# A change to a kernel

A Trainium2 kernel in Tile for eight cores. Each change is traced through the code before it is run; then its result is given, and at the end why.

## The inputs

From the reference program:

~~~python
D_MODEL = 1024
BATCH = 1
SEQ = 1024
DEPTH = 1
HG_HEADS = 4
HG_DK = 128
HG_DV = 128
HG_CHUNK = 64
HG_QK_WIDTH = HG_HEADS * HG_DK
HG_V_WIDTH = HG_HEADS * HG_DV
ATT_Q_HEADS = 8
ATT_KV_HEADS = 2
ATT_GROUP = ATT_Q_HEADS // ATT_KV_HEADS
ATT_HEAD_DIM = 64
ATT_Q_WIDTH = ATT_Q_HEADS * ATT_HEAD_DIM
ATT_KV_WIDTH = ATT_KV_HEADS * ATT_HEAD_DIM
WINDOW = 128
ATT_BLOCK = 128
PROJ_SIZES = (HG_QK_WIDTH, HG_QK_WIDTH, HG_V_WIDTH, HG_V_WIDTH,
              ATT_Q_WIDTH, ATT_KV_WIDTH, ATT_KV_WIDTH, D_MODEL, D_MODEL)
PROJ_WIDTH = sum(PROJ_SIZES)
N_GROUPS = 4
EXPERTS_PER_GROUP = 8
N_EXPERTS = N_GROUPS * EXPERTS_PER_GROUP
TOP_K_IN_GROUP = 2
D_EXPERT = 512
MOE_BLOCK = 256
DN_ALPHA = (2.0 * DEPTH) ** 0.25
DN_BETA = (8.0 * DEPTH) ** -0.25
LN_EPS = 1e-5
RMS_EPS = 1e-6
NEG_INF = -1e30
kernel_name = "hybrid_hgrn2_swa_hiermoe_deepnorm"
_drawn_inputs = setup_float32
def setup_float32(seed: int = 0) -> dict:
    key = jax.random.key(0)
    ks = jax.random.split(key, 20)
    n = jax.random.normal
    f32 = jnp.float32
    L = DEPTH
    return {
        "x": n(ks[0], (BATCH, SEQ, D_MODEL), f32),
        "lb_logits": 0.1 * n(ks[1], (DEPTH + 1, HG_QK_WIDTH), f32),
        "w_in": n(ks[2], (L, D_MODEL, PROJ_WIDTH), f32) * D_MODEL ** -0.5,
        "hg_norm_w": 1.0 + 0.02 * n(ks[3], (L, HG_DV), f32),
        "sinks": 0.5 * n(ks[4], (L, ATT_Q_HEADS), f32),
        "w_branch_a": n(ks[5], (L, HG_V_WIDTH, D_MODEL), f32) * HG_V_WIDTH ** -0.5,
        "w_branch_b": n(ks[6], (L, ATT_Q_WIDTH, D_MODEL), f32) * ATT_Q_WIDTH ** -0.5,
        "w_out": n(ks[7], (L, D_MODEL, D_MODEL), f32) * (D_MODEL ** -0.5 * DN_BETA),
        "ln1_g": 1.0 + 0.02 * n(ks[8], (L, D_MODEL), f32),
        "ln1_b": 0.02 * n(ks[9], (L, D_MODEL), f32),
        "router_group_w": n(ks[10], (L, D_MODEL, N_GROUPS), f32) * D_MODEL ** -0.5,
        "router_group_b": 0.01 * n(ks[11], (L, N_GROUPS), f32),
        "router_expert_w": n(ks[12], (L, D_MODEL, N_EXPERTS), f32) * D_MODEL ** -0.5,
        "router_expert_b": 0.01 * n(ks[13], (L, N_EXPERTS), f32),
        "w_exp_gate": n(ks[14], (L, N_EXPERTS, D_MODEL, D_EXPERT), f32) * D_MODEL ** -0.5,
        "w_exp_up": n(ks[15], (L, N_EXPERTS, D_MODEL, D_EXPERT), f32) * D_MODEL ** -0.5,
        "w_exp_down": n(ks[16], (L, N_EXPERTS, D_EXPERT, D_MODEL), f32) * (D_EXPERT ** -0.5 * DN_BETA),
        "ln2_g": 1.0 + 0.02 * n(ks[17], (L, D_MODEL), f32),
        "ln2_b": 0.02 * n(ks[18], (L, D_MODEL), f32),
    }
def setup_float32(seed=0):
    import zlib
    import numpy as np
    out = dict(_drawn_inputs(seed))
    spreads = {}
    factors = {'lb_logits': 7.395,
     'hg_norm_w': 22.478,
     'sinks': 19.7,
     'router_group_b': 25.445,
     'router_expert_b': 5.706,
     'ln2_g': 8.265,
     'ln2_b': 8.349}
    for name, (base, spread) in spreads.items():
        noise = np.random.default_rng([zlib.crc32(name.encode()), seed]).standard_normal(out[name].shape)
        drawn = base * np.exp(spread * noise) if base else spread * noise
        out[name] = __import__('jax').numpy.asarray(drawn.astype(out[name].dtype))
    for name, factor in factors.items():
        out[name] = (out[name] * factor).astype(out[name].dtype)
    return out
def setup_inputs():
    return {k: jnp.asarray(v).astype(jnp.bfloat16) for k, v in setup_float32(0).items()}
~~~

## The kernel

This version passes the check below.

~~~python
import ml_dtypes
import numpy as np
import concourse.bass as bass
from concourse import mybir
ACT = mybir.ActivationFunctionType
ALU = mybir.AluOpType
AX = mybir.AxisListType
BF = mybir.dt.bfloat16
F32 = mybir.dt.float32
I32 = mybir.dt.int32
U32 = mybir.dt.uint32
U16 = mybir.dt.uint16
GROUP = [list(range(8))]
ALPHA = 2.0 ** 0.25
O_HQ, O_HF, O_HI, O_HG, O_AQ, O_AK, O_AV, O_GA = 0, 512, 1024, 1536, 2048, 2560, 2688, 2816
NEG = -1e30
CAP = 128
def input_shard_spec():
    e = ("core_a", "core_b", "hbm")
    return {
        "w_exp_gate": (None, e, None, None),
        "w_exp_up": (None, e, None, None),
        "w_exp_down": (None, e, None, None),
    }
def _constants():
    b16 = ml_dtypes.bfloat16
    t = np.arange(128)
    ident = np.eye(128)
    csuf = (t[:, None] > t[None, :]).astype(np.float64)
    before = (t[:, None] < t[None, :]).astype(np.float64)
    ones = np.ones((128, 128))
    iota = np.broadcast_to(t[None, :].astype(np.float64), (128, 128))
    small = np.concatenate([ident, csuf, before, ones, ones / 128.0, iota], 1)
    lev = np.zeros((8, 128, 128))
    msk = np.zeros((8, 128, 128))
    for i in range(7):
        m = 64 >> i
        for a in range(128):
            base = a // (2 * m) * 2 * m
            r = base + m - 1
            if a > r:
                lev[i, r + 1 : a + 1, a] = 1
                msk[i, base : base + m, a] = 1
            else:
                lev[i, a + 1 : r + 1, a] = 1
    lev[7] = t[:, None] <= t[None, :]
    msk[7] = ident
    lev = lev.transpose(1, 0, 2).reshape(128, 1024)
    msk = msk.transpose(1, 0, 2).reshape(128, 1024)
    dist = t[:, None] + 128 - np.arange(256)[None, :]
    ok = (dist >= 0) & (dist < 128)
    al = np.zeros((2, 4, 128, 2, 256))
    for f in range(2):
        for h in range(4):
            for j in range(2):
                s = 2.0 ** (-(2 * h + j + 1))
                v = ok if f else ok & (np.arange(256) >= 128)[None, :]
                al[f, h, :, j] = np.where(v, -s * dist, NEG)
    vc = np.zeros((128, 8, 4, 5))
    vc[..., 0] = t[:, None, None]
    vc[..., 1] = np.arange(8)[None, :, None]
    vc[..., 4] = 1.0
    flag = np.zeros((8, 128, 1), np.float32)
    flag[4:] = 1.0
    trash = (1024.0 + t)[:, None].astype(np.float32)
    return dict(
        small=small.astype(b16),
        lev=lev.astype(b16),
        msk=msk.astype(np.uint16),
        al=al.reshape(8, 128, 512).astype(b16),
        vc=vc.reshape(128, 160).astype(b16),
        flag=flag,
        trash=trash,
    )
def kernel(tc, ins, outs):
    nc = tc.nc
    V, S, P, T, SP = nc.vector, nc.scalar, nc.gpsimd, nc.tensor, nc.sync
    out = outs[0]
    K = {k: nc.inline_tensor(np.ascontiguousarray(v), name="cst_" + k) for k, v in _constants().items()}
    x = ins["x"][0]
    w_in = ins["w_in"][0]
    pid = nc.sync.partition_id()
    head = nc.sync.snap(pid % 4)
    half = nc.sync.snap(pid // 4)
    S.preload_act_table_set("natural_log_exp_and_others")
    def rows(ap):
        return ap.rearrange("(k p) f -> p k f", p=128)
    def tt(out, a, b, op, eng=None):
        (eng or V).tensor_tensor(out=out, in0=a, in1=b, op=op)
    def mm(o, l, r, start, stop):
        T.matmul(o, lhsT=l, rhs=r, start=start, stop=stop)
    with (
        tc.block(schedule_with_timeline_sim=True),
        tc.sbuf_pool(name="keep", bufs=1) as kp,
        tc.psum_pool(name="ps", bufs=1) as pp,
        tc.tile_pool(name="dr", bufs=1, space=bass.MemoryType.DRAM) as dp,
    ):
        def bank(dt=F32, tag="g"):
            return pp.tile([128, 512 if dt == F32 else 1024], dt, name="bank", tag="bank_" + tag, bufs=dict(g=2, h=3, l=2, t=1)[tag])
        small = kp.tile([128, 768], BF, name="small")
        SP.dma_start(out=small[:], in_=K["small"][:])
        ident, csuf, before = small[:, 0:128], small[:, 128:256], small[:, 256:384]
        ones, mean, iota = small[:, 384:512], small[:, 512:640], small[:, 640:768]
        wts = {}
        def expert_tiles(pool, es):
            for e in es:
                t = pool.tile([128, 3, 4096], BF, name=f"we{e}")
                expert_views(e, t, 0, 0)
        def expert_views(e, t, j0, i0):
            for i in range(i0, t.shape[1]):
                a = t[:, i, :].rearrange("p (a b) -> p a b", a=4 if j0 + i == 2 else 8)
                wts[e, j0 + i] = (t, i, a)
        def expert_loads(e, js=(0, 1, 2), after=None):
            for j in js:
                t, i, a = wts[e, j]
                if after is not None:
                    P.tensor_copy(out=t[0:1, i, 0:1], in_=after[0:1, 0:1])
                SP.dma_start(out=a, in_=rows(ins["w_exp_" + ("gate", "up", "down")[j]][0, e]))
        expert_tiles(kp, (0, 1))
        expert_views(2, kp.tile([128, 2, 4096], BF, name="we2"), 0, 0)
        x1d = dp.tile([1024, 1024], BF, name="x1d")
        part = dp.tile([1152, 1024], BF, name="part")
        wr = kp.tile([128, 8, 36], BF, name="wr")
        br = kp.tile([1, 36], BF, name="br")
        vc = kp.tile([128, 8, 4, 5], BF, name="vc")
        trash = kp.tile([128, 1], F32, name="trash")
        x1 = kp.tile([128, 1024], BF, name="x1")
        zero = kp.tile([128, 2, 512], BF, name="zero")
        eps = kp.tile([128, 2], F32, name="eps")
        V.memset(eps[:, 0:1], 1e-6)
        V.memset(eps[:, 1:2], 1e-5)
        lnp = kp.tile([128, 2, 1024], BF, name="lnp")
        def layer_norm(z, gb, o, pool):
            st = pool.tile([128, 2, 6], F32, name="st")
            mv = pool.tile([128, 2], F32, name="mv")
            rs = pool.tile([128, 1], F32, name="rs")
            for i in range(2):
                V.bn_stats(out=st[:, i, :], in_=z[:, i * 512 : (i + 1) * 512])
            V.bn_aggr(out=mv[:], in_=st[:].rearrange("p a b -> p (a b)"))
            S.activation(out=rs[:], in_=mv[:, 1:2], func=ACT.Ln, bias=eps[:, 1:2])
            S.activation(out=rs[:], in_=rs[:], func=ACT.Exp, scale=-0.5)
            n = pool.tile([128, 1024], BF, name="nrm")
            V.tensor_scalar(out=n[:], in0=z[:], scalar1=mv[:, 0:1], scalar2=rs[:], op0=ALU.subtract, op1=ALU.mult)
            tt(n[:], n[:], gb[:, 0, :], ALU.mult)
            tt(o, n[:], gb[:, 1, :], ALU.add)
        late = tc.sbuf_pool(name="late", bufs=1, side="right", reuse_waits="tile")
        with tc.sbuf_pool(name="own", bufs=1) as ow:
            orc = ow.tile([128, 8, 64], BF, name="orc")
            arc = ow.tile([128, 8, 64], BF, name="arc")
            grc = ow.tile([128, 8, 4, 64], BF, name="grc")
            wba = ow.tile([128, 4, 1024], BF, name="wba")
            wbb = ow.tile([128, 4, 1024], BF, name="wbb")
            wo = ow.tile([128, 8, 1024], BF, name="wo")
            xr = ow.tile([128, 1024], BF, name="xr")
            with tc.sbuf_pool(name="mix", bufs=1, side="right") as mx:
                lev = mx.tile([128, 1024], BF, name="lev")
                msk = mx.tile([128, 8, 128], U16, name="msk")
                SP.dma_start(out=lev[:], in_=K["lev"][:])
                xn = mx.tile([128, 5, 1024], BF, name="xn", tag="xnE")
                wA = mx.tile([128, 8, 320], BF, name="wA", tag="wAg")
                wB = mx.tile([128, 8, 512], BF, name="wB")
                wG = mx.tile([128, 8, 512], BF, name="wG")
                lbt = mx.tile([128, 2, 128], BF, name="lbt")
                alb = mx.tile([128, 2, 512], BF, name="alb")
                flag = mx.tile([128, 1], F32, name="flag")
                snk = mx.tile([128, 2], BF, name="snk")
                nw = mx.tile([128, 1], BF, name="nw")
                def col(o, n):
                    return rows(w_in[:, bass.ds(o, n)])
                SP.dma_start(out=xn[:, 0, :], in_=x[bass.ds(half * 512, 128), :])
                SP.dma_start(out=wA[:, :, 0:128], in_=col(O_HF + head * 128, 128))
                for c in range(1, 4):
                    SP.dma_start(out=xn[:, c, :], in_=x[bass.ds(half * 512 + c * 128, 128), :])
                for i in range(2):
                    SP.dma_start(
                        out=lbt[:, i, :],
                        in_=ins["lb_logits"][i, bass.ds(head * 128, 128)].partition_broadcast(128),
                    )
                SP.dma_start(out=wB[:, :, 0:128], in_=col(O_HQ + head * 128, 128))
                SP.dma_start(out=wA[:, :, 128:256], in_=col(O_HI + head * 128, 128))
                SP.dma_start(out=wA[:, :, 256:320], in_=col(O_AV + (head // 2) * 64, 64))
                SP.dma_start(out=msk[:], in_=K["msk"][:].rearrange("p (a b) -> p a b", a=8))
                SP.dma_start(out=wB[:, :, 256:384], in_=col(O_AQ + head * 128, 128))
                SP.dma_start(out=wB[:, :, 384:448], in_=col(O_AK + (head // 2) * 64, 64))
                SP.dma_start(out=wB[:, :, 448:512], in_=col(O_AK + (head // 2) * 64, 64))
                SP.dma_start(out=xn[:, 4, :], in_=x[bass.ds(half * 384, 128), :])
                SP.dma_start(out=alb[:, 0, :], in_=K["al"][bass.ds(pid, 1)].rearrange("a p f -> (a p) f"))
                SP.dma_start(out=alb[:, 1, :], in_=K["al"][bass.ds(head + 4, 1)].rearrange("a p f -> (a p) f"))
                SP.dma_start(out=snk[:], in_=ins["sinks"][0, bass.ds(head * 2, 2)].partition_broadcast(128))
                SP.dma_start(out=flag[:], in_=K["flag"][bass.ds(pid, 1)].rearrange("a p f -> (a p) f"))
                SP.dma_start(out=nw[:], in_=ins["hg_norm_w"][:].rearrange("a p -> p a"), allow_slow_non_contiguous=True)
                SP.dma_start(out=wB[:, :, 128:256], in_=col(O_HG + head * 128, 128))
                SP.dma_start(out=wG[:], in_=col(O_GA + head * 512, 512))
                SP.dma_start(out=wba[:], in_=rows(ins["w_branch_a"][0]))
                SP.dma_start(out=wbb[:], in_=rows(ins["w_branch_b"][0]))
                F4 = [128, 4, 128]
                xT = mx.tile([128, 8, 640], BF, name="xT")
                ef = mx.tile(F4, F32, name="ef", tag="ope", bufs=5)
                def transpose_x(c):
                    tp = bank(BF, "l")
                    for d in range(8):
                        T.transpose(tp[:, d * 128 : (d + 1) * 128], xn[:, c, d * 128 : (d + 1) * 128], ident)
                    o = xT[:, :, c * 128 : (c + 1) * 128]
                    i = tp[:].rearrange("p (a b) -> p a b", a=8)
                    V.tensor_copy(out=o[:, 0:4, :], in_=i[:, 0:4, :])
                    S.copy(o[:, 4:8, :], i[:, 4:8, :])
                pf = bank(F32, "h")
                for c in range(4):
                    transpose_x(c)
                    for d in range(8):
                        mm(pf[:, c * 128 : (c + 1) * 128], xT[:, d, c * 128 : (c + 1) * 128], wA[:, d, 0:128], d == 0, d == 7)
                S.activation(out=ef[:].rearrange("p a b -> p (a b)"), in_=pf[:], func=ACT.Exp, scale=-1.0)
                lb = mx.tile([128, 128], F32, name="lb")
                tt(lb[:], lbt[:, 1, :], lbt[:, 0, :], ALU.subtract)
                V.tensor_scalar(out=lb[:], in0=lb[:], scalar1=40.0, scalar2=None, op0=ALU.min)
                S.activation(out=lb[:], in_=lb[:], func=ACT.Exp)
                S.activation(out=lb[:], in_=lb[:], func=ACT.Ln, bias=1.0)
                S.activation(out=lb[:], in_=lb[:], func=ACT.Exp, scale=-1.0)
                V.tensor_scalar(out=ef[:], in0=ef[:], scalar1=1e18, scalar2=None, op0=ALU.min)
                le = mx.tile(F4, F32, name="le", tag="ope", bufs=5)
                lbb = lb[:].unsqueeze(1).to_broadcast(F4)
                a1 = mx.tile(F4, F32, name="a1", tag="ope", bufs=5)
                a2 = mx.tile(F4, F32, name="a2", tag="ope", bufs=5)
                hi = mx.tile(F4, BF, name="hi")
                lo = mx.tile(F4, BF, name="lo")
                kk = mx.tile(F4, BF, name="kk")
                S.activation(out=a1[:], in_=ef[:], func=ACT.Ln, bias=1.0)
                tt(le[:], ef[:], lbb, ALU.mult)
                S.activation(out=a2[:], in_=le[:], func=ACT.Ln, bias=1.0)
                tt(a2[:], a2[:], a1[:], ALU.subtract)
                V.tensor_copy(out=hi[:], in_=a2[:])
                tt(lo[:], a2[:], hi[:], ALU.subtract)
                S.activation(out=a1[:], in_=a1[:], func=ACT.Exp, scale=-1.0)
                tt(ef[:], ef[:], le[:], ALU.subtract)
                tt(kk[:], ef[:], a1[:], ALU.mult)
                def proj(o):
                    p = bank()
                    for d in range(8):
                        mm(p[:], o[:, d, :], xT[:, d, 0:512], d == 0, d == 7)
                    return p
                def sigmoid(p, o=None):
                    e = mx.tile([128, 512], F32, name="sge", tag="ope", bufs=5)
                    S.activation(out=e[:], in_=p[:], func=ACT.Exp, scale=-1.0)
                    V.tensor_scalar(out=e[:], in0=e[:], scalar1=1e18, scalar2=None, op0=ALU.min)
                    S.activation(out=e[:], in_=e[:], func=ACT.Ln, bias=1.0)
                    S.activation(out=e[:] if o is None else o, in_=e[:] if o is None else e[:].rearrange("p (a b) -> p a b", a=8), func=ACT.Exp, scale=-1.0)
                    return e
                pq = proj(wB[:, :, 0:128])
                eq = sigmoid(pq)
                qs = mx.tile([128, 512], BF, name="qs")
                tt(qs[:], pq[:], eq[:], ALU.mult)
                vt = mx.tile([128, 4, 192], BF, name="vt")
                for c in range(4):
                    pa = bank()
                    for d in range(8):
                        mm(pa[:, 0:192], xT[:, d, c * 128 : (c + 1) * 128], wA[:, d, 128:320], d == 0, d == 7)
                    S.copy(vt[:, c, :], pa[:, 0:192])
                pu = bank(F32, "h")
                mm(pu[:], csuf, hi[:].rearrange("p a b -> p (a b)"), True, False)
                mm(pu[:], csuf, lo[:].rearrange("p a b -> p (a b)"), False, True)
                ks = mx.tile(F4, BF, name="ks")
                S.activation(out=ks[:].rearrange("p a b -> p (a b)"), in_=pu[:], func=ACT.Exp)
                tt(ks[:], ks[:], kk[:], ALU.mult)
                E = mx.tile([128, 8, 4, 128], BF, name="E", tag="xnE")
                dec = mx.tile([128, 4], F32, name="dec")
                def decays(g):
                    for c in range(4):
                        pd = bank(F32, "h")
                        mm(pd[:], hi[:, c, :], lev[:, g * 512 : (g + 1) * 512], True, False)
                        mm(pd[:], lo[:, c, :], lev[:, g * 512 : (g + 1) * 512], False, True)
                        if g == 1:
                            S.activation(out=dec[:, c : c + 1], in_=pd[:, 511:512], func=ACT.Exp)
                        S.activation(
                            out=E[:, g * 4 : g * 4 + 4, c, :],
                            in_=pd[:].rearrange("p (a b) -> p a b", a=4),
                            func=ACT.Exp,
                        )
                decays(1)
                pt = bank(F32, "h")
                for c in range(4):
                    mm(pt[:, c * 128 : (c + 1) * 128], ks[:, c, :], vt[:, c, 0:128], True, True)
                st = mx.tile(F4, F32, name="stt")
                fin = mx.tile([128, 128], BF, name="fin")
                V.tensor_copy(out=st[:, 1, :], in_=pt[:, 0:128])
                for c in range(1, 4):
                    V.scalar_tensor_tensor(
                        out=st[:, c + 1, :] if c < 3 else fin[:],
                        in0=st[:, c, :],
                        scalar=dec[:, c : c + 1],
                        in1=pt[:, c * 128 : (c + 1) * 128],
                        op0=ALU.mult,
                        op1=ALU.add,
                    )
                frc = mx.tile([128, 8, 128], BF, name="frc")
                with tc.collective(replica_groups=GROUP, shared_outs=[frc[:]], sems=1) as cc:
                    (rv,) = cc.sems
                    n = cc.remote_dma_broadcast_einops(frc[:], fin[:], remote_sem=rv, repeat="R p f -> S p R f")
                    cc.wait_inc(rv, n, acquire=[frc[:]])
                P.tensor_copy(out=wo[0:1, 0, 0:1], in_=frc[0:1, 0, 0:1])
                P.tensor_copy(out=lnp[0:1, :, 0:1], in_=frc[0:1, 0:2, 0:1])
                P.tensor_copy(out=wr[0:1, 0, 0:5:4], in_=frc[0:1, 0, 0:2])
                SP.dma_start(out=wo[:], in_=rows(ins["w_out"][0]))
                for f in range(2):
                    SP.dma_start(out=xr[f * 64 : (f + 1) * 64, :], in_=x[bass.ds(pid * 64 + f * 512, 64), :])
                SP.dma_start(out=lnp[:, 0, :], in_=ins["ln1_g"][0].partition_broadcast(128))
                SP.dma_start(out=lnp[:, 1, :], in_=ins["ln1_b"][0].partition_broadcast(128))
                SP.dma_start(out=wr[:, :, 0:4], in_=rows(ins["router_group_w"][0]), allow_slow_non_contiguous=True)
                SP.dma_start(out=wr[:, :, 4:36], in_=rows(ins["router_expert_w"][0]), allow_slow_non_contiguous=True)
                SP.dma_start(out=br[:, 0:4], in_=ins["router_group_b"][:])
                SP.dma_start(out=br[:, 4:36], in_=ins["router_expert_b"][:])
                SP.dma_start(out=vc[:], in_=K["vc"][:].rearrange("p (a b c) -> p a b c", a=8, b=4))
                SP.dma_start(out=trash[:], in_=K["trash"][:])
                expert_loads(0, after=frc[:, 0, :])
                expert_loads(1, (0,), after=frc[:, 0, :])
                decays(0)
                pk = bank(BF, "h")
                for c in range(4):
                    T.transpose(pk[:, c * 128 : (c + 1) * 128], kk[:, c, :], ident)
                kT = mx.tile([128, 512], BF, name="kTh")
                V.tensor_copy(out=kT[:], in_=pk[:, 0:512])
                sT = mx.tile(F4, BF, name="sT")
                p0 = bank(F32, "h")
                for c in range(4):
                    mm(p0[:, c * 128 : (c + 1) * 128], kT[:, c * 128 : (c + 1) * 128], qs[:, c * 128 : (c + 1) * 128], True, True)
                tt(sT[:], p0[:].rearrange("p (a b) -> p a b", a=4), ident.unsqueeze(1).to_broadcast(F4), ALU.mult)
                for i in (4, 5, 6, 0, 1, 2, 3):
                    m = 64 >> i
                    Z = mx.tile([128, 512], BF, name="Z", tag="Z", bufs=3)
                    def halves(ap, j):
                        return ap.rearrange("p (b w m) -> p b w m", w=2, m=m)[:, :, j, :]
                    Ei = E[:, i, :, :].rearrange("p c t -> p (c t)")
                    tt(halves(Z[:], 0), halves(Ei, 0), halves(kT[:], 0), ALU.mult, P)
                    tt(halves(Z[:], 1), halves(Ei, 1), halves(qs[:], 1), ALU.mult)
                    pz = bank(F32, "h")
                    for c in range(4):
                        z = Z[:, c * 128 : (c + 1) * 128]
                        mm(pz[:, c * 64 : (c + 1) * 64].rearrange("p (b m) -> p b m", m=m), z, halves(z, 1), True, True)
                    mk = halves(msk[:, i, :], 1)
                    V.copy_predicated(
                        out=sT[:].rearrange("p c (b w m) -> p c b w m", w=2, m=m)[:, :, :, 1, :],
                        mask=mk.unsqueeze(1).to_broadcast([128, 4, 64 // m, m]),
                        data=pz[:, 0:256].rearrange("p (c b m) -> p c b m", c=4, m=m),
                    )
                qB = mx.tile([128, 512], BF, name="qB")
                tt(qB[:], qs[:], E[:, 7, :, :].rearrange("p c t -> p (c t)"), ALU.mult)
                with tc.collective(replica_groups=GROUP, shared_outs=[orc[:], arc[:], grc[:]], sems=3) as cc:
                    incs = {}
                    def flat(t):
                        return t[:].rearrange("p r c t -> p r (c t)") if len(t.shape) == 4 else t[:]
                    def send(i, dst, src):
                        incs[i] = cc.remote_dma_broadcast_einops(
                            flat(dst), flat(src), remote_sem=cc.sems[i], rearrange="R p S f -> S p R f"
                        )
                    pg = proj(wB[:, :, 128:256])
                    eg = sigmoid(pg)
                    nwf = mx.tile([128, 1], F32, name="nwf")
                    V.tensor_copy(out=nwf[:], in_=nw[:])
                    gw_ = mx.tile([128, 512], BF, name="gw_")
                    V.scalar_tensor_tensor(out=gw_[:], in0=pg[:], scalar=nwf[:], in1=eg[:], op0=ALU.mult, op1=ALU.mult)
                    sin = mx.tile([128, 128], F32, name="sin")
                    vhead = nc.vector.snap(nc.vector.partition_id() % 4)
                    V.tensor_scalar(
                        out=sin[:],
                        in0=frc[:].rearrange("p a b -> p (a b)")[:, bass.ds(vhead * 128, 128)],
                        scalar1=flag[:],
                        scalar2=None,
                        op0=ALU.mult,
                    )
                    sb = mx.tile(F4, BF, name="sb")
                    V.tensor_copy(out=sb[:, 0, :], in_=sin[:])
                    for c in range(1, 4):
                        if c > 1:
                            tt(dec[:, c - 1 : c], dec[:, c - 1 : c], dec[:, c - 2 : c - 1], ALU.mult)
                        V.scalar_tensor_tensor(
                            out=sb[:, c, :], in0=sin[:], scalar=dec[:, c - 1 : c], in1=st[:, c, :], op0=ALU.mult, op1=ALU.add
                        )
                    po = bank(F32, "h")
                    for c in range(4):
                        o = po[:, c * 128 : (c + 1) * 128]
                        mm(o, vt[:, c, 0:128], sT[:, c, :], True, False)
                        mm(o, sb[:, c, :], qB[:, c * 128 : (c + 1) * 128], False, True)
                    sq = mx.tile([128, 512], BF, name="sq")
                    S.activation(out=sq[:], in_=po[:], func=ACT.Square)
                    pm = bank(F32, "h")
                    mm(pm[:], mean, sq[:], True, True)
                    hsd = mx.tile([128, 8, 64], BF, name="hsd")
                    ot = mx.tile([128, 512], BF, name="ot")
                    tt(ot[:], po[:], gw_[:], ALU.mult)
                    rst = mx.tile([128, 512], F32, name="rst", tag="ope", bufs=5)
                    S.activation(out=rst[:], in_=pm[:], func=ACT.Ln, bias=eps[:, 0:1])
                    S.activation(out=rst[:], in_=rst[:], func=ACT.Exp, scale=-0.5)
                    tt(hsd[:], ot[:].rearrange("p (a b) -> p a b", a=8), rst[:].rearrange("p (a b) -> p a b", a=8), ALU.mult)
                    send(0, orc, hsd)
                    transpose_x(4)
                    kTa = mx.tile([128, 640], BF, name="kTa")
                    qT = mx.tile([128, 2, 512], BF, name="qT")
                    P.memset(qT[64:128, 0, :], 0.0)
                    P.memset(qT[0:64, 1, :], 0.0)
                    p = proj(wB[:, :, 256:384])
                    for j in range(2):
                        r = slice(j * 64, j * 64 + 64)
                        S.activation(out=qT[r, j, :], in_=p[r, :], func=ACT.Copy, scale=0.125)
                    p = proj(wB[:, :, 384:512])
                    S.copy(kTa[:, 128:640], p[:])
                    p = bank()
                    for d in range(8):
                        mm(p[:, 0:128], wB[:, d, 384:512], xT[:, d, 512:640], d == 0, d == 7)
                    S.copy(kTa[:, 0:128], p[:, 0:128])
                    vh = mx.tile([128, 64], BF, name="vh")
                    pa = bank()
                    for d in range(8):
                        mm(pa[:, 0:64], xT[:, d, 512:640], wA[:, d, 256:320], d == 0, d == 7)
                    S.copy(vh[:], pa[:, 0:64])
                    snf = mx.tile([128, 2], F32, name="snf")
                    V.tensor_copy(out=snf[:], in_=snk[:])
                    A2 = [128, 2, 256]
                    alv = alb[:].rearrange("p v (j k) -> p v j k", j=2)
                    prs = {}
                    for u in range(2):
                        for j in range(2):
                            pl = bank(F32, "l")
                            for w in range(2):
                                n = 2 * u + w
                                o = pl[:, w * 256 : (w + 1) * 256]
                                mm(o, ident, alv[:, w if u == 0 else 1, j, :], True, False)
                                mm(o, qT[:, j, n * 128 : (n + 1) * 128], kTa[:, n * 128 : n * 128 + 256], False, True)
                            sm = mx.tile([128, 4, 2], F32, name="sm", tag="sm", bufs=4)
                            V.reduce_max(out=sm[:, 0, :], in_=pl[:].rearrange("p (a b) -> p a b", a=2), axis=AX.X)
                            V.tensor_scalar(
                                out=sm[:, 1, :], in0=sm[:, 0, :], scalar1=snf[:, j : j + 1], scalar2=-1.0, op0=ALU.max, op1=ALU.mult
                            )
                            pr = mx.tile(A2, BF, name="pr", tag="pr", bufs=4)
                            for w in range(2):
                                S.activation(
                                    out=pr[:, w, :], in_=pl[:, w * 256 : (w + 1) * 256], func=ACT.Exp, bias=sm[:, 1, w : w + 1], accum_out=sm[:, 2, w : w + 1]
                                )
                            S.activation(out=sm[:, 3, :], in_=sm[:, 1, :], func=ACT.Exp, bias=snf[:, j : j + 1])
                            tt(sm[:, 3, :], sm[:, 3, :], sm[:, 2, :], ALU.add)
                            V.reciprocal(sm[:, 3, :], sm[:, 3, :])
                            for w in range(2):
                                V.tensor_scalar(out=pr[:, w, :], in0=pr[:, w, :], scalar1=sm[:, 3, w : w + 1], scalar2=None, op0=ALU.mult)
                            prs[u, j] = pr
                    asd = mx.tile([128, 8, 64], BF, name="asd")
                    for u in range(2):
                        pv = bank(F32, "l")
                        for j in range(2):
                            r = slice(j * 64, j * 64 + 64)
                            pr = prs[u, j]
                            tpp = bank(BF, "t")
                            for q in range(4):
                                T.transpose(tpp[:, q * 128 : (q + 1) * 128], pr[:, q // 2, (q % 2) * 128 : (q % 2) * 128 + 128], ident)
                            pT = mx.tile([128, 4, 128], BF, name="pT", tag="pT", bufs=2)
                            S.copy(pT[:].rearrange("p a b -> p (a b)"), tpp[:, 0:512])
                            for w in range(2):
                                for b in range(2):
                                    i = 2 * u + w + b
                                    vk = vh[:] if i == 0 else vt[:, i - 1, 128:192]
                                    mm(pv[r, w * 128 : (w + 1) * 128], vk, pT[:, w * 2 + b, :], b == 0, b == 1)
                        S.copy(asd[:, 4 * u : 4 * u + 4, :], pv[:, 0:256].rearrange("p (a b) -> p a b", a=4))
                    send(1, arc, asd)
                    gsd = mx.tile([128, 8, 4, 64], BF, name="gsd", tag="wAg")
                    for ct in range(4):
                        sigmoid(proj(wG[:, :, ct * 128 : (ct + 1) * 128]), gsd[:, :, ct, :])
                    send(2, grc, gsd)
                    for i, t in enumerate((orc, arc, grc)):
                        cc.wait_inc(cc.sems[i], incs[i], acquire=[t[:]])
            lt = late.__enter__()
            expert_tiles(lt, (3,))
            expert_views(2, lt.tile([128, 1, 4096], BF, name="wd2"), 2, 0)
            def zero_part(a, after):
                P.tensor_copy(out=zero[0:1, a, 0:1], in_=after)
                P.memset(zero[:, a, :], 0.0)
                SP.dma_start(
                    out=part[a * 512 : (a + 1) * 512, :].rearrange("(p a) (h f) -> p (a h) f", p=128, h=2),
                    in_=zero[:, a : a + 1, :].to_broadcast([128, 8, 512]),
                )
            expert_loads(1, (1, 2), after=grc[:, 0, 0, :])
            expert_loads(2, (0,), after=grc[:, 0, 0, :])
            lw = lt
            mT = lw.tile([128, 8, 128], BF, name="mT")
            tmp = lw.tile([128, 4, 128], BF, name="tmp")
            tm2 = lw.tile([128, 4, 128], BF, name="tm2")
            gv = grc[:].rearrange("p (f h) c t -> p h c f t", f=2)
            def v4(ap):
                return ap.rearrange("p c (f t) -> p c f t", f=2)
            ps = {}
            for br_, (w, o) in enumerate(((wba, orc), (wbb, arc))):
                ov = o[:].rearrange("p (f h) t -> p h f t", f=2)
                for b in range(2):
                    p = bank(F32, "h" if br_ == 0 else "l")
                    for c in range(4):
                        j = b * 4 + c
                        for k in range(4):
                            mm(p[:, c * 128 : (c + 1) * 128], w[:, k, j * 128 : (j + 1) * 128], ov[:, k], k == 0, k == 3)
                    ps[br_, b] = p[:].rearrange("p (c f t) -> p c f t", c=4, f=2)
            for b in range(2):
                tt(v4(tmp[:]), ps[0, b], gv[:, b], ALU.mult)
                tt(v4(tm2[:]), ps[1, b], gv[:, 2 + b], ALU.mult)
                tt(mT[:, b * 4 : b * 4 + 4, :], tmp[:], tm2[:], ALU.add)
            z = lw.tile([128, 1024], F32, name="z")
            for i in range(2):
                p = bank()
                for j in range(8):
                    mm(p[:], mT[:, j, :], wo[:, j, i * 512 : (i + 1) * 512], j == 0, j == 7)
                s = slice(i * 512, (i + 1) * 512)
                V.scalar_tensor_tensor(out=z[:, s], in0=xr[:, s], scalar=ALPHA, in1=p[:], op0=ALU.mult, op1=ALU.add)
            layer_norm(z, lnp, x1[:], lw)
        with tc.sbuf_pool(name="moe", bufs=1) as mo:
            wrc = mo.tile([128, 8, 4], F32, name="wrc")
            with tc.collective(replica_groups=GROUP, shared_outs=[x1d[:], wrc[:]], sems=2) as cc:
                n0 = cc.remote_dma_broadcast_einops(
                    x1d[:].rearrange("(r p) f -> p r f", r=8), x1[:], remote_sem=cc.sems[0], repeat="R p f -> S p R f"
                )
                x1T = mo.tile([128, 8, 128], BF, name="x1T")
                tp = bank(BF, "t")
                for d in range(8):
                    T.transpose(tp[:, d * 128 : (d + 1) * 128], x1[:, d * 128 : (d + 1) * 128], ident)
                V.tensor_copy(out=x1T[:].rearrange("p a b -> p (a b)"), in_=tp[:])
                p = bank()
                for d in range(8):
                    mm(p[:, 0:36], x1T[:, d, :], wr[:, d, :], d == 0, False)
                mm(p[:, 0:36], ones[0:1, :], br[0:1, :], False, True)
                lg = mo.tile([128, 36], F32, name="rlg")
                V.tensor_copy(out=lg[:], in_=p[:, 0:36])
                r1 = mo.tile([128, 8], F32, name="r1")
                V.reduce_max(out=r1[:, 0:1], in_=lg[:, 0:4], axis=AX.X)
                V.tensor_scalar(out=r1[:, 1:2], in0=r1[:, 0:1], scalar1=-1.0, scalar2=None, op0=ALU.mult)
                eg4 = mo.tile([128, 4], F32, name="eg4")
                S.activation(out=eg4[:], in_=lg[:, 0:4], func=ACT.Exp, bias=r1[:, 1:2], accum_out=r1[:, 2:3])
                V.reciprocal(r1[:, 2:3], r1[:, 2:3])
                pen = mo.tile([128, 4], F32, name="pen")
                V.tensor_scalar(out=pen[:], in0=lg[:, 0:4], scalar1=r1[:, 0:1], scalar2=1e30, op0=ALU.is_lt, op1=ALU.mult)
                el = mo.tile([128, 4, 8], F32, name="el")
                tt(el[:], lg[:, 4:36].rearrange("p (a b) -> p a b", a=4), pen[:].unsqueeze(2).to_broadcast([128, 4, 8]), ALU.subtract)
                elf = el[:].rearrange("p a b -> p (a b)")
                t8 = mo.tile([128, 8], F32, name="t8")
                V.max(out=t8[:], in_=elf)
                tt(r1[:, 3:4], t8[:, 1:2], t8[:, 0:1], ALU.subtract)
                S.activation(out=r1[:, 3:4], in_=r1[:, 3:4], func=ACT.Exp)
                V.tensor_scalar(out=r1[:, 3:4], in0=r1[:, 3:4], scalar1=1.0, scalar2=None, op0=ALU.add)
                V.reciprocal(r1[:, 3:4], r1[:, 3:4])
                tt(r1[:, 4:5], r1[:, 2:3], r1[:, 3:4], ALU.mult)
                tt(r1[:, 5:6], r1[:, 2:3], r1[:, 4:5], ALU.subtract)
                ww = mo.tile([128, 32], F32, name="ww")
                w2 = mo.tile([128, 32], F32, name="w2")
                V.tensor_scalar(out=ww[:], in0=elf, scalar1=t8[:, 0:1], scalar2=r1[:, 4:5], op0=ALU.is_equal, op1=ALU.mult)
                V.tensor_scalar(out=w2[:], in0=elf, scalar1=t8[:, 1:2], scalar2=r1[:, 5:6], op0=ALU.is_equal, op1=ALU.mult)
                tt(ww[:], ww[:], w2[:], ALU.add)
                n1 = cc.remote_dma_broadcast_einops(
                    wrc[:], ww[:].rearrange("p (a b) -> p a b", a=8), remote_sem=cc.sems[1], rearrange="R p S f -> S p R f"
                )
                cc.wait_inc(cc.sems[1], n1, acquire=[wrc[:]])
                cc.wait_inc(cc.sems[0], n0, acquire=[x1d[:]])
            R4 = [128, 8, 4]
            M = mo.tile(R4, BF, name="M")
            V.tensor_scalar(out=M[:], in0=wrc[:], scalar1=0.0, scalar2=None, op0=ALU.is_gt)
            V.tensor_copy(out=vc[:, :, :, 2], in_=wrc[:])
            tt(vc[:, :, :, 3], wrc[:], vc[:, :, :, 2], ALU.subtract)
            expert_loads(2, (1,), after=M[:, 0, :])
            Mf = M[:].rearrange("p a b -> p (a b)")
            pp_ = bank()
            mm(pp_[:, 0:32], before, Mf, True, False)
            for d in range(1, 8):
                mm(pp_[:, d * 4 : 32], ones, Mf[:, 0 : 32 - d * 4], False, d == 7)
            pos = mo.tile(R4, F32, name="pos")
            posf = pos[:].rearrange("p a b -> p (a b)")
            V.scalar_tensor_tensor(out=posf, in0=pp_[:, 0:32], scalar=1.0, in1=Mf, op0=ALU.add, op1=ALU.mult)
            V.tensor_scalar(out=posf, in0=posf, scalar1=-1.0, scalar2=None, op0=ALU.add)
            pc = bank(F32, "h")
            for d in range(8):
                mm(pc[:, 0:4], ones, M[:, d, :], d == 0, d == 7)
            more = mo.tile([1, 16], F32, name="more")
            nmore = mo.tile([1, 1], I32, name="nmore")
            V.reduce_max(out=more[:, 8:9], in_=pc[0:1, 0:4], axis=AX.X)
            V.tensor_scalar(out=more[:, 0:7], in0=iota[0:1, 1:8], scalar1=float(CAP), scalar2=more[:, 8:9], op0=ALU.mult, op1=ALU.is_lt)
            V.reduce_sum(out=more[:, 9:10], in_=more[:, 0:7], axis=AX.X)
            V.tensor_copy(out=nmore[:], in_=more[:, 9:10])
            def moe_pass(first):
                sl = mo.tile([128, 4, 5], F32, name="sl", tag="sl")
                gi = mo.tile([128, 4], I32, name="gi", tag="gi")
                sw = mo.tile([128, 4], F32, name="sw", tag="sw")
                inv = mo.tile([128, 4], F32, name="inv", tag="inv")
                si = mo.tile([128, 4], I32, name="si", tag="si")
                xgs = []
                for e in range(4):
                    OH = mo.tile([128, 8, 128], BF, name="OH", tag="OH", bufs=2)
                    for r in range(8):
                        V.tensor_scalar(out=OH[:, r, :], in0=iota, scalar1=pos[:, r, e : e + 1], scalar2=None, op0=ALU.is_equal)
                    pi = bank(F32, "h")
                    for r in range(8):
                        mm(pi[:, 0:5], OH[:, r, :], vc[:, r, e, :], r == 0, r == 7)
                    V.tensor_copy(out=sl[:, e, :], in_=pi[:, 0:5])
                    V.scalar_tensor_tensor(
                        out=gi[:, e : e + 1], in0=sl[:, e, 1:2], scalar=128.0, in1=sl[:, e, 0:1], op0=ALU.mult, op1=ALU.add
                    )
                    xg = mo.tile([128, 1024], BF, name="xg", tag="xg", bufs=4)
                    P.indirect_dma_start(
                        out=xg[:],
                        out_offset=None,
                        in_=x1d[:],
                        in_offset=bass.IndirectOffsetOnAxis(ap=gi[:, e : e + 1].bitcast(U32), axis=0),
                    )
                    xgs.append(xg)
                tt(sw[:], sl[:, :, 2], sl[:, :, 3], ALU.add)
                V.tensor_scalar(out=inv[:], in0=sl[:, :, 4], scalar1=-1.0, scalar2=1.0, op0=ALU.mult, op1=ALU.add)
                V.scalar_tensor_tensor(out=si[:], in0=inv[:], scalar=trash[:], in1=gi[:], op0=ALU.mult, op1=ALU.add)
                if first:
                    zero_part(0, xgs[0][0:1, 0:1])
                    zero_part(1, xgs[0][0:1, 0:1])
                    expert_loads(2, (2,), after=xgs[1][:])
                    expert_loads(3, after=xgs[1][:])
                    P.tensor_copy(out=lnp[0:1, :, 0:1], in_=xgs[3][0:1, 0:2].unsqueeze(2))
                    SP.dma_start(out=lnp[:, 0, :], in_=ins["ln2_g"][0].partition_broadcast(128))
                    SP.dma_start(out=lnp[:, 1, :], in_=ins["ln2_b"][0].partition_broadcast(128))
                for e in range(4):
                    xg = xgs[e]
                    tp = bank(BF, "l")
                    for d in range(8):
                        T.transpose(tp[:, d * 128 : (d + 1) * 128], xg[:, d * 128 : (d + 1) * 128], ident)
                    xgT = mo.tile([128, 8, 128], BF, name="xgT", tag="xgT", bufs=2)
                    V.tensor_copy(out=xgT[:].rearrange("p a b -> p (a b)"), in_=tp[:])
                    ph = []
                    for w in (wts[e, 0][2], wts[e, 1][2]):
                        p = bank(F32, "h")
                        for f in range(4):
                            for d in range(8):
                                mm(p[:, f * 128 : (f + 1) * 128], w[:, d, f * 128 : (f + 1) * 128], xgT[:, d, :], d == 0, d == 7)
                        ph.append(p)
                    sg = mo.tile([128, 512], F32, name="sg", tag="sg", bufs=2)
                    S.activation(out=sg[:], in_=ph[0][:], func=ACT.Silu)
                    h = mo.tile([128, 4, 128], BF, name="h", tag="h", bufs=2)
                    tt(h[:].rearrange("p a b -> p (a b)"), ph[1][:], sg[:], ALU.mult)
                    y = mo.tile([128, 1024], BF, name="y", tag="y", bufs=4)
                    for i in range(2):
                        p = bank()
                        for f in range(4):
                            mm(p[:], h[:, f, :], wts[e, 2][2][:, f, i * 512 : (i + 1) * 512], f == 0, f == 3)
                        o = y[:, i * 512 : (i + 1) * 512]
                        if i:
                            S.activation(out=o, in_=p[:], func=ACT.Copy, scale=sw[:, e : e + 1])
                        else:
                            V.tensor_scalar(out=o, in0=p[:], scalar1=sw[:, e : e + 1], scalar2=None, op0=ALU.mult)
                    P.indirect_dma_start(
                        out=part[:],
                        out_offset=bass.IndirectOffsetOnAxis(ap=si[:, e : e + 1].bitcast(U32), axis=0),
                        in_=y[:],
                        in_offset=None,
                        compute_op=ALU.add,
                    )
            moe_pass(True)
            n_more = nc.values_load(nmore[:], min_val=0, max_val=7)
            with tc.If(n_more > 0):
                with tc.For_i(0, n_more):
                    V.tensor_scalar(out=posf, in0=posf, scalar1=float(-CAP), scalar2=None, op0=ALU.add)
                    moe_pass(False)
            tc.keep_in_program_order(S.preload_act_table_set("natural_log_exp_and_others"))
            z = mo.tile([128, 1024], F32, name="z2")
            st = mo.tile([128, 2, 6], F32, name="st2")
            prc = [mo.tile([128, 8, 512], BF, name=f"prc{i}") for i in range(2)]
            pv_ = part[0:1024, :].rearrange("(r p) f -> p r f", r=8)
            with tc.collective(replica_groups=GROUP, shared_outs=[p[:] for p in prc], sems=2) as cc:
                ns = []
                for i in range(2):
                    ns.append(
                        cc.remote_dma_broadcast_einops(
                            prc[i][:], pv_[:, :, i * 512 : (i + 1) * 512], remote_sem=cc.sems[i], rearrange="R p S f -> S p R f"
                        )
                    )
                for i in range(2):
                    cc.wait_inc(cc.sems[i], ns[i], acquire=[prc[i][:]])
            for i in range(2):
                s = slice(i * 512, (i + 1) * 512)
                p = bank(F32, "h")
                for r in range(8):
                    mm(p[:], ident, prc[i][:, r, :], r == 0, r == 7)
                V.scalar_tensor_tensor(out=z[:, s], in0=x1[:, s], scalar=ALPHA, in1=p[:], op0=ALU.mult, op1=ALU.add)
                V.bn_stats(out=st[:, i, :], in_=z[:, s])
            mv = mo.tile([128, 2], F32, name="mv2")
            rs = mo.tile([128, 2], F32, name="rs2")
            V.bn_aggr(out=mv[:], in_=st[:].rearrange("p a b -> p (a b)"))
            S.activation(out=rs[:, 0:1], in_=mv[:, 1:2], func=ACT.Ln, bias=eps[:, 1:2])
            S.activation(out=rs[:, 0:1], in_=rs[:, 0:1], func=ACT.Exp, scale=-0.5)
            x2 = mo.tile([128, 1024], BF, name="x2")
            fin2 = [mo.tile([128, 8, 512], BF, name=f"fin{i}") for i in range(2)]
            for i in range(2):
                s = slice(i * 512, (i + 1) * 512)
                n = x2[:, s]
                V.tensor_scalar(out=n, in0=z[:, s], scalar1=mv[:, 0:1], scalar2=rs[:, 0:1], op0=ALU.subtract, op1=ALU.mult)
                tt(n, n, lnp[:, 0, s], ALU.mult)
                tt(n, n, lnp[:, 1, s], ALU.add)
            with tc.collective(replica_groups=GROUP, shared_outs=[p[:] for p in fin2], sems=2) as cc:
                ns = []
                for i in range(2):
                    ns.append(
                        cc.remote_dma_broadcast_einops(
                            fin2[i][:], x2[:, i * 512 : (i + 1) * 512], remote_sem=cc.sems[i], repeat="R p f -> S p R f"
                        )
                    )
                for i in range(2):
                    cc.wait_inc(cc.sems[i], ns[i], acquire=[fin2[i][:]])
            for i in range(2):
                for f in range(2):
                    SP.dma_start(
                        out=out[0][f * 512 : (f + 1) * 512, i * 512 : (i + 1) * 512].rearrange("(r t) f -> t r f", r=8),
                        in_=fin2[i][f * 64 : (f + 1) * 64, :, :],
                    )
        late.__exit__(None, None, None)
~~~

## The check

Each version is built for the chip and then run in the instruction-level simulator with its race detector on. The run must end, and the outputs must be finite and agree with the reference within bounds. A version can fail by a data race, a semaphore race, a deadlock, NaN or inf, wrong values, a read of memory that it has not written, or a refusal by the build. The simulator fills memory that was never written with NaN and refuses most reads of bytes that still belong to an earlier tile. Tile gives a tile its slot at its first write; tiles of one tag take their slots in the order in which the code first writes them, while other ready work may be reordered; a deadlock over slots is found when the kernel is built.

## Change 1, to the kernel above

~~~diff
--- before.py
+++ after.py
@@ -2,6 +2,7 @@
 import numpy as np
 import concourse.bass as bass
 from concourse import mybir
+from concourse.replica_groups import CoreAddress, get_dma_mask_from_physical, logical_to_physical_core_id
 ACT = mybir.ActivationFunctionType
 ALU = mybir.AluOpType
 AX = mybir.AxisListType
@@ -89,12 +90,13 @@
         (eng or V).tensor_tensor(out=out, in0=a, in1=b, op=op)
     def mm(o, l, r, start, stop):
         T.matmul(o, lhsT=l, rhs=r, start=start, stop=stop)
+    blk = tc.block(schedule_with_timeline_sim=True)
     with (
-        tc.block(schedule_with_timeline_sim=True),
         tc.sbuf_pool(name="keep", bufs=1) as kp,
         tc.psum_pool(name="ps", bufs=1) as pp,
         tc.tile_pool(name="dr", bufs=1, space=bass.MemoryType.DRAM) as dp,
     ):
+        blk.__enter__()
         def bank(dt=F32, tag="g"):
             return pp.tile([128, 512 if dt == F32 else 1024], dt, name="bank", tag="bank_" + tag, bufs=dict(g=2, h=3, l=2, t=1)[tag])
         small = kp.tile([128, 768], BF, name="small")
@@ -657,6 +659,9 @@
             z = mo.tile([128, 1024], F32, name="z2")
             st = mo.tile([128, 2, 6], F32, name="st2")
             prc = [mo.tile([128, 8, 512], BF, name=f"prc{i}") for i in range(2)]
+            fin2 = [mo.tile([128, 8, 512], BF, name=f"fin{i}") for i in range(2)]
+            for i in range(2):
+                P.memset(fin2[i][:], 0.0)
             pv_ = part[0:1024, :].rearrange("(r p) f -> p r f", r=8)
             with tc.collective(replica_groups=GROUP, shared_outs=[p[:] for p in prc], sems=2) as cc:
                 ns = []
@@ -682,26 +687,42 @@
             S.activation(out=rs[:, 0:1], in_=rs[:, 0:1], func=ACT.Exp, scale=-0.5)
             x2 = mo.tile([128, 1024], BF, name="x2")
             fin2 = [mo.tile([128, 8, 512], BF, name=f"fin{i}") for i in range(2)]
+            nm = mo.tile([128, 1], F32, name="nm2")
+            V.scalar_tensor_tensor(out=nm[:], in0=mv[:, 0:1], scalar=-1.0, in1=rs[:, 0:1], op0=ALU.mult, op1=ALU.mult)
             for i in range(2):
                 s = slice(i * 512, (i + 1) * 512)
                 n = x2[:, s]
-                V.tensor_scalar(out=n, in0=z[:, s], scalar1=mv[:, 0:1], scalar2=rs[:, 0:1], op0=ALU.subtract, op1=ALU.mult)
+                if i:
+                    S.activation(out=n, in_=z[:, s], func=ACT.Identity, scale=rs[:, 0:1], bias=nm[:])
+                else:
+                    V.tensor_scalar(out=n, in0=z[:, s], scalar1=mv[:, 0:1], scalar2=rs[:, 0:1], op0=ALU.subtract, op1=ALU.mult)
                 tt(n, n, lnp[:, 0, s], ALU.mult)
                 tt(n, n, lnp[:, 1, s], ALU.add)
+            blk.__exit__(None, None, None)
             with tc.collective(replica_groups=GROUP, shared_outs=[p[:] for p in fin2], sems=2) as cc:
-                ns = []
-                for i in range(2):
-                    ns.append(
-                        cc.remote_dma_broadcast_einops(
-                            fin2[i][:], x2[:, i * 512 : (i + 1) * 512], remote_sem=cc.sems[i], repeat="R p f -> S p R f"
-                        )
-                    )
-                for i in range(2):
-                    cc.wait_inc(cc.sems[i], ns[i], acquire=[fin2[i][:]])
+                for arm in tc.SwitchCoreId([mybir.EngineType.Pool], n=128):
+                    me, rank, node = arm.pa.phys % 128, arm.logical % 8, arm.node_id_4
+                    base = arm.logical - rank
+                    phys = [logical_to_physical_core_id(base + r, node) for r in range(8)]
+                    if rank == 0:
+                        cc.wait_entry_barrier(synchronizes=[p[:] for p in fin2])
+                        total = sum(bin(get_dma_mask_from_physical(phys[r], phys[0])).count("1") for r in range(1, 8))
+                        for i in range(2):
+                            cc.wait_inc(cc.sems[i], total, acquire=[fin2[i][:]])
+                    else:
+                        to = CoreAddress.from_physical(phys[0])
+                        for i in range(2):
+                            cc.remote_dma(
+                                fin2[i][:, rank, :],
+                                x2[:, i * 512 : (i + 1) * 512],
+                                remote_sem=cc.sems[i],
+                                pid=to.pnc,
+                                routing_id=to.rid,
+                                dma_engine_mask=get_dma_mask_from_physical(phys[rank], phys[0]),
+                            )
             for i in range(2):
                 for f in range(2):
-                    SP.dma_start(
-                        out=out[0][f * 512 : (f + 1) * 512, i * 512 : (i + 1) * 512].rearrange("(r t) f -> t r f", r=8),
-                        in_=fin2[i][f * 64 : (f + 1) * 64, :, :],
-                    )
+                    o = out[0][f * 512 : (f + 1) * 512, i * 512 : (i + 1) * 512].rearrange("(r t) f -> t r f", r=8)
+                    SP.dma_start(out=o[:, 0, :], in_=x2[f * 64 : (f + 1) * 64, i * 512 : (i + 1) * 512])
+                    SP.dma_start(out=o[:, 1:8, :], in_=fin2[i][f * 64 : (f + 1) * 64, 1:8, :])
         late.__exit__(None, None, None)
~~~

### Trace

1. Hunks in order.
 - Import: three core-address helpers.
 - Block: `tc.block` becomes `blk`, entered after the pools `kp`, `pp`, `dp` open.
 - Before the `prc` collective: `fin2` is created (names `fin0`, `fin1`, [128, 8, 512] bf16, pool `moe`, bufs=1), with `P.memset(fin2[i][:], 0.0)`.
 - Normalisation: `nm` [128,1] F32; half i=1 moves to ScalarE.
 - The unchanged context line `fin2 = [mo.tile(... name=f"fin{i}") ...]` remains below the memset.
 - `blk.__exit__` comes before the last collective.
 - Collective: the broadcast to eight ranks becomes a gather into rank 0 through `SwitchCoreId` on Pool; two semaphores.
 - Output: slot 0 is stored from `x2`, slots 1:8 from `fin2`.

2. Block move. `blk.__enter__()` precedes every instruction, since `small` and its load follow it. `blk.__exit__(None, None, None)` comes after the `x2` loop. The last collective and the stores then lie outside the block, still inside the `TileContext` and the pools. Does an instruction lose its ordering there? Tile records dependencies by tile access, and `x2` is read by the sends and stores under its own name. No printed line breaks that order. How the builder treats an early exit is not printed, so nothing more rests on it.

3. Normalisation. `nm = (mv * -1.0) * rs` has two [128,1] F32 operands in SBUF, both starting at partition 0, so the quadrant condition is met. `S.activation(out=n, in_=z[:, s], func=ACT.Identity, scale=rs[:, 0:1], bias=nm[:])` gives z·rs − mean·rs, the same as (z − mean)·rs. The Trainium skill's page on ScalarE says an ACTIVATE takes [128,1] pointer scale and bias, and lists identity among the filler functions of every set. `rs[:, 0:1]` is written by the Ln and Exp activations before `nm` reads it. Both halves of `x2` are then multiplied and added in place by `lnp`. The values are right for i=0 and i=1.

4. Space. Each `fin` tile takes 8·512·2 = 8192 bytes per partition. The second pair carries the same names, so if the name gives the tag, the slots are shared and the peak does not grow. `nm` adds one small tile. The growth is small and no sum is needed.

5. Slots for `fin0`. The first generation gets its slot at the memset; its last access is also the memset, as the Python name is rebound before any other use. The second generation can take the slot once the memset is done. Could that deadlock? The first generation's release waits only on Pool's memset, which waits on no later work. No cycle appears. The memset is legal: GpSimd writing SBUF.

6. Who writes the second `fin2`? Five places name it: the collective's `shared_outs=[p[:] for p in fin2]`, the `synchronizes` of `cc.wait_entry_barrier` and the `acquire` of `cc.wait_inc` in rank 0's arm, the sends, and the final stores. By hand:
 - rank 0: no local write. Ranks 1 to 7 send into `fin2[i][:, rank, :]`, so slots 1..7 are written remotely. Slot 0 is never written.
 - rank 1: its arm runs `cc.remote_dma(fin2[i][:, 1, :], x2[...], ..., pid=to.pnc, routing_id=to.rid)`, with `to` built from `phys[0]`. The destination is rank 0's memory. Rank 1's own `fin2` gets nothing.
 - rank 4 and rank 7: the same, slots 4 and 7 of rank 0.
 So on ranks 1..7 no instruction of any core writes the second-generation `fin2`.

7. Who reads it? The stores lie outside the switch, so every rank runs `SP.dma_start(out=o[:, 1:8, :], in_=fin2[i][f * 64 : (f + 1) * 64, 1:8, :])` for i=0,1 and f=0,1. On rank 0 the seven slots read are exactly the seven sent, and `o[:, 0, :]` comes from `x2`; slot 0 is not read. On rank 1 the four stores read 7·512 elements per partition that nobody wrote under this tile.

8. Does the memset cover those reads? Its target is the earlier Python list. The later `fin2 = [...]` makes new tiles, and the memset bytes belong to the earlier ones. If both generations share a slot, the zeros physically lie there, but the bytes still belong to an earlier tile, and the simulator refuses such a read. If the second pair were given a separate slot, the bytes would be unwritten or left from something else, which is also a bad read. Does `shared_outs` count as a local write? It declares a target; the only `acquire=[fin2[i][:]]` is in rank 0's arm, and on rank 1 no data arrives. The suspicion does not close.

9. Semaphores. Rank 0 waits on `cc.sems[i]` for `total`, the sum of mask bits over r = 1..7. Each of seven senders issues one DMA per i with the same `get_dma_mask_from_physical(phys[rank], phys[0])`. If each masked engine adds one, the sum equals `total` for sems[0] and, separately, for sems[1]. The DMA page of the Trainium skill says a semaphore counts the participating engines, and warns against a shared semaphore passing early; here the wait is for the whole sum of all senders, so no partial count can meet it. The increment size of `remote_dma` is not printed.

10. Entry ordering. `cc.wait_entry_barrier(synchronizes=...)` appears only in rank 0's arm. Do senders wait until rank 0's slot is free? The barrier's and `remote_dma`'s inner signals are not printed, so a race against rank 0's memset can be neither established nor closed. On rank 0 the memset's tiles have no later access of their own, and the memset comes before the `prc` exchange in code order.

11. Output values. Rank 0's rows are rank r's `x2` rows f·64..f·64+63 at `o[:, r, :]`, matching the earlier layout "(r t) f". Even with the zeros readable, ranks 1..7 would store zeros for seven slots; whether those copies are compared is not printed.

12. Weighing. Normalisation, space and counts hold as far as printed. The fault met on every schedule is the final store on ranks 1..7, reading tiles rebound after the memset and never written there. The entry order is only a possible fault. The forecast is a refused read of unwritten or earlier-tile bytes; finite zeros would be the outcome only if that read were let through.

Verdict before the run: it reads memory that it has not written, or goes out of bounds (chance of passing: 9 in 100).

### Result

The version read memory that it had not written, or went out of bounds.

~~~text
concourse.bass_interp.WorkerFailure: Worker process crashed during simulation: 2 (exit code 1), 3 (exit code 1), 4 (exit code 1), 5 (exit code 1), 6 (exit code 1), 8 (exit code 1)
Worker 2 raised RuntimeError: Attempt to read data for sbuf tensor fin0_2063 (id: 186) accessed memory that's potentially conflicting with
- fin0_2025 (line 662, id: 181)
(The other workers' errors are in this exception's `raised`, and on stderr.)
~~~

## Trying a fix

Step 8 found this fault. The refused tile fin0_2063 (id 186) is the second-generation fin0, and fin0_2025 (line 662, id 181) is the memset one. A repair must keep line 662's zeroed tiles as the gather's target, so the later rebinding of `fin2` goes.

~~~diff
--- before.py
+++ after.py
@@ -687,5 +687,4 @@
             S.activation(out=rs[:, 0:1], in_=rs[:, 0:1], func=ACT.Exp, scale=-0.5)
             x2 = mo.tile([128, 1024], BF, name="x2")
-            fin2 = [mo.tile([128, 8, 512], BF, name=f"fin{i}") for i in range(2)]
             nm = mo.tile([128, 1], F32, name="nm2")
             V.scalar_tensor_tensor(out=nm[:], in0=mv[:, 0:1], scalar=-1.0, in1=rs[:, 0:1], op0=ALU.mult, op1=ALU.mult)
~~~

With one pair of tiles, `P.memset` writes the very bytes that ranks 1 to 7 store, and on rank 0 the seven sends replace the zeros in slots 1 to 7. Space does not grow. The remaining risk is the entry order: the memset is now a write to the target itself, so the peers' sends must be held until it is done. The collective names both tiles in `shared_outs` and the barrier names them too, which makes a pass likely. Chance of passing: 80 in 100.

The patched version passed the check.

The run confirms that one pair of `fin2` tiles closes the fault (the patched version was not run on a chip). The patch cures it, adds no order beyond the change's own memset, and gives up no part of the change. No other place needs mending. Keeping line 662's pair was not the only repair, as the try's "must" says: a memset of the later pair would also have written the tiles that the stores read. Ranks 1 to 7 still store zeros in seven slots, which the check accepted. The entry barrier and the early block exit passed in the same run, neither tested alone. That the peers' sends are held until rank 0's memset is done rests on signals inside the barrier and the sends that are not printed; only the pass with the race detector on speaks for it.

## Why change 1 failed

The rule comes from the check: most reads of bytes that still belong to an earlier tile are refused, these stores' reads among them; and a new `mo.tile` call under the same Python name makes a new tile. Before the change the broadcast filled all eight slots of `fin2` on every rank, so each rank's stores read written bytes.

On a chip the other ranks would likely store whatever the bytes hold, probably the same zeros if the slot is shared (not run).

The trace in hindsight. The forecast was right. Steps 6 to 8 decided it and hold.

One sentence of step 2 is false: `blk.__enter__()` does not precede every instruction, since `S.preload_act_table_set("natural_log_exp_and_others")` stands before the `with`, as it stood before the block in the first kernel; the failure does not turn on it. The left-out builder lines behind steps 2, 9 and 10 stayed open there; the patched version keeps the block exit, the counts and the entry barrier unchanged, and the check passed with them. Step 11's doubt is settled too: zeros stored by the other ranks did not fail it.

On step 9, the wait itself holds no engine: later accesses to the acquired `fin2` tiles wait for its count. The stores after the join wait for the largest count over the arms on every rank, and the join pads the counts of ranks 1 to 7 up to it.

To carry over. When a change initialises a tile earlier so that cores which receive nothing can read it, check that the reads still name the tile that was initialised. If a later line rebinds the Python name to a new tile, the initialisation belongs to the old one, and the new tile needs a write of its own before it is read.
